# A change to a kernel

A Trainium2 kernel in Tile for eight cores. Each change is traced through the code before it is run; then its result is given, and at the end why.

## The inputs

From the reference program:

~~~python
D_MODEL = 1024
BATCH = 1
SEQ = 256
DEPTH = 1
HEAD_DIM = 64
FOX_HEADS = 8
NSA_HEADS = 8
NSA_KV_GROUPS = 2
NSA_HPG = NSA_HEADS // NSA_KV_GROUPS
FOX_WIDTH = FOX_HEADS * HEAD_DIM
NSA_WIDTH = NSA_HEADS * HEAD_DIM
NSA_KV_WIDTH = NSA_KV_GROUPS * HEAD_DIM
CMP_BLOCK = 32
CMP_STRIDE = 16
SEL_BLOCK = 64
SEL_TOPN = 16
WINDOW = 512
FOX_Q_BLOCK = 128
NSA_Q_BLOCK = 64
REL_BUCKETS = 32
REL_MAX_DIST = 128
N_EXPERTS = 32
TOP_K = 4
D_EXPERT = D_MODEL
SWIGLU_LIMIT = 7.0
SWIGLU_ALPHA = 1.702
MOE_BLOCK = 256
RMS_EPS = 1e-6
NEG = -1e30
BIG = 1e9
IN_SIZES = (FOX_WIDTH, FOX_WIDTH, FOX_WIDTH, FOX_HEADS, NSA_WIDTH,
            NSA_KV_WIDTH, NSA_KV_WIDTH, NSA_KV_WIDTH, NSA_KV_WIDTH, NSA_KV_WIDTH, NSA_KV_WIDTH,
            3 * NSA_HEADS, D_MODEL, D_MODEL)
IN_WIDTH = sum(IN_SIZES)
kernel_name = "hybrid_fox_nsa_moe_block"
_drawn_inputs = setup_float32
def setup_float32(seed: int = 0) -> dict:
    key = jax.random.key(0)
    ks = jax.random.split(key, 32)
    f32 = jnp.float32
    L, D, E, F = DEPTH, D_MODEL, N_EXPERTS, D_EXPERT
    def nrm(k, shape, s):
        return jax.random.normal(k, shape, f32) * s
    return {
        "x": nrm(ks[0], (BATCH, SEQ, D), 1.0),
        "c": nrm(ks[1], (BATCH, D), 1.0),
        "w_ada": nrm(ks[2], (L, D, 6 * D), 0.5 * D ** -0.5),
        "b_ada": nrm(ks[3], (L, 6 * D), 0.02),
        "g_mix_pre": 1.0 + nrm(ks[4], (L, D), 0.05),
        "g_mix_post": 1.0 + nrm(ks[5], (L, D), 0.05),
        "w_in": nrm(ks[6], (L, D, IN_WIDTH), D ** -0.5),
        "b_forget": jax.random.uniform(ks[7], (L, FOX_HEADS), f32, 3.0, 6.0),
        "pe_k": nrm(ks[8], (L, CMP_BLOCK, HEAD_DIM), 0.5),
        "pe_v": nrm(ks[9], (L, CMP_BLOCK, HEAD_DIM), 0.5),
        "w_cmp_k": nrm(ks[10], (L, CMP_BLOCK * HEAD_DIM, HEAD_DIM), (CMP_BLOCK * HEAD_DIM) ** -0.5),
        "w_cmp_v": nrm(ks[11], (L, CMP_BLOCK * HEAD_DIM, HEAD_DIM), (CMP_BLOCK * HEAD_DIM) ** -0.5),
        "w_fox_proj": nrm(ks[12], (L, FOX_WIDTH, D), FOX_WIDTH ** -0.5),
        "w_nsa_proj": nrm(ks[13], (L, NSA_WIDTH, D), NSA_WIDTH ** -0.5),
        "w_mix_out": nrm(ks[14], (L, D, D), D ** -0.5),
        "rel_bias": nrm(ks[15], (REL_BUCKETS, NSA_HEADS), 0.5),
        "g_ffn_pre": 1.0 + nrm(ks[16], (L, D), 0.05),
        "g_ffn_post": 1.0 + nrm(ks[17], (L, D), 0.05),
        "w_router": nrm(ks[18], (L, D, E), D ** -0.5),
        "b_router": nrm(ks[19], (L, E), 0.01),
        "w_gate": nrm(ks[20], (L, E, D, F), D ** -0.5),
        "b_gate": nrm(ks[21], (L, E, F), 0.01),
        "w_up": nrm(ks[22], (L, E, D, F), D ** -0.5),
        "b_up": nrm(ks[23], (L, E, F), 0.01),
        "w_down": nrm(ks[24], (L, E, F, D), F ** -0.5),
        "b_down": nrm(ks[25], (L, E, D), 0.01),
    }
def setup_float32(seed=0):
    import zlib
    import numpy as np
    out = dict(_drawn_inputs(seed))
    spreads = {}
    factors = {'pe_k': 8.0,
     'g_ffn_post': 4.176,
     'b_router': 3.065,
     'b_gate': 8.0,
     'b_up': 8.0,
     'b_down': 8.0}
    for name, (base, spread) in spreads.items():
        noise = np.random.default_rng([zlib.crc32(name.encode()), seed]).standard_normal(out[name].shape)
        drawn = base * np.exp(spread * noise) if base else spread * noise
        out[name] = __import__('jax').numpy.asarray(drawn.astype(out[name].dtype))
    for name, factor in factors.items():
        out[name] = (out[name] * factor).astype(out[name].dtype)
    return out
def setup_inputs():
    return {k: jnp.asarray(v).astype(jnp.bfloat16) for k, v in setup_float32(0).items()}
~~~

## The kernel

This version passes the check below. Parts that the changes do not touch are left out, as marked.

~~~python
import numpy as np
import ml_dtypes
import concourse.bass as bass
from concourse import mybir
# ... lines 5 to 10 stand in the diff
ALL8 = ("core_a", "core_b", "hbm")
GROUPS = [list(range(8))]
NEG = -1e30
def input_shard_spec():
    return {
        "w_ada": (None, None, ALL8),
        "b_ada": (None, ALL8),
        "b_forget": (None, ALL8),
        "w_fox_proj": (None, None, ALL8),
        "w_nsa_proj": (None, None, ALL8),
        "w_mix_out": (None, None, ALL8),
# ... lines 22 to 25 left out
        "b_gate": (None, ALL8, None),
        "b_up": (None, ALL8, None),
        "b_down": (None, ALL8, None),
    }
def _bf(a):
    return np.ascontiguousarray(np.asarray(a, np.float32).astype(ml_dtypes.bfloat16))
def _bucket(n):
    if n < 16:
        return n
    return min(31, 16 + int(np.log(n / 16.0) / np.log(8.0) * 16))
def _constants():
    i = np.arange(128)
    ident = (i[:, None] == i[None, :]).astype(np.float32)
    upper = (i[:, None] <= i[None, :]).astype(np.float32)
# ... lines 40 to 51 stand in the diff
        d = 255 - j
        if d >= 0:
            oh[_bucket(d), j] = 1.0
        else:
            oh[32, j] = NEG
# ... lines 57 to 65 stand in the diff
    w_in = ins["w_in"]
    cst_d = nc.inline_tensor(_constants(), name="cst_tab")
    oh_d = nc.inline_tensor(_onehot(), name="onehot_tab")
    toe_d = nc.dram_tensor("toeplitz_row", [1, 512], BF)
    keep = tc.alloc_tile_pool(name="keep", bufs=1)
    wring = tc.alloc_tile_pool(name="wring", bufs=5)
    work = tc.alloc_tile_pool(name="work", bufs=1)
    early = tc.alloc_tile_pool(name="early", bufs=1)
# ... lines 74 to 82 stand in the diff
    uo = cst[:, 128:384]
    upper = cst[:, 128:256]
# ... lines 85 to 111 stand in the diff
    wmg = early.tile([128, 8, 256], BF, name="wmg")
    r64 = pid * 64
    g64 = (pid // 4) * 64
# ... lines 115 to 179 stand in the diff
    V.memset(onesf[:], 1.0)
    def rstd_from(ss, o):
        S.activation(o, ss, ACT.Ln, bias=eps[0:o.shape[0], :], scale=1.0 / 1024.0)
# ... lines 183 to 188 stand in the diff
    S.activation(sg[:], psm[:, 0:8], ACT.Exp, scale=-1.0)
    V.tensor_scalar_add(sg[:], sg[:], 1.0)
    V.reciprocal(sg[:], sg[:])
    V.tensor_mul(sg[:], sg[:], psm[:, 0:8])
    chl = work.tile([128, 8, 2], BF, name="chl")
    V.tensor_copy(chl[:, :, 0], sg[:])
    V.tensor_sub(chl[:, :, 1], sg[:], chl[:, :, 0])
    junk = early.tile([128, 2, 1024], BF, name="junk")
    ssx = work.tile([128, 2], F32, name="ssx")
    S.activation(junk[:, 0, :], xt[:, 0, :], ACT.Square, accum_out=ssx[:, 0:1])
    V.scalar_tensor_tensor(junk[:, 1, :], xt[:, 1, :], 1.0, xt[:, 1, :], op0=ALU.mult, op1=ALU.mult, accum_out=ssx[:, 1:2])
# ... lines 200 to 202 left out
    pxt = [bank(4 + j, [128, 4, 256], BF, f"pxt{j}") for j in range(2)]
    for a in range(2):
        for k in range(8):
            T.transpose(pxt[k // 4][:, k % 4, 128 * a:128 * a + 128], xt[:, a, 128 * k:128 * k + 128], ident)
    prs = bank(2, [128, 256], F32, "prs")
    for a in range(2):
        T.matmul(prs[:, 128 * a:128 * a + 128], onesf[:], dg[:, a, :], start=True, stop=True)
    rsb = work.tile([128, 256], F32, name="rsb")
    rstd_from(prs[:], rsb[:])
    xnT = early.tile([128, 8, 256], F32, name="xnT")
    for j in range(2):
        V.tensor_mul(xnT[:, 4 * j:4 * j + 4, :], pxt[j][:], rsb[:].unsqueeze(1).to_broadcast([128, 4, 256]))
# ... lines 215 to 233 stand in the diff
        n = cc.remote_dma_broadcast_einops(ada[:], adao[:], remote_sem=rs, repeat="R p f -> S p R f")
        cc.wait_inc(rs, n, acquire=[ada[:]])
    adaf = ada[:].rearrange("p r f -> p (r f)")
    bm = work.tile([128, 2, 256], BF, name="bm")
    for a in range(2):
        src = toe_d[0, :]
        src = bass.AP(src.tensor, src.offset + 128 - 128 * a, [[1, 128], [1, 128 * (a + 1)]])
# ... lines 241 to 257 stand in the diff
    p2 = bank(4, [128, 2, 256], F32, "p2")
    for a in range(2):
        for k in range(8):
            T.matmul(pn[:, a, 0:196], hT[:, k, 128 * a:128 * a + 128], wn[:, k, :], start=(k == 0), stop=(k == 7))
    z = work.tile([128, 2], F32, name="z")
    V.tensor_scalar_add(z[:], pn[:, :, 192], bfg[:, 0:1])
    az = work.tile([128, 2], F32, name="az")
    V.scalar_tensor_tensor(az[:], z[:], -1.0, z[:], op0=ALU.mult, op1=ALU.max)
    S.activation(az[:], az[:], ACT.Exp, scale=-1.0)
    S.activation(az[:], az[:], ACT.Ln, bias=1.0)
    gts = work.tile([128, 2, 3], F32, name="gts")
    S.activation(gts[:], pn[:, :, 193:196], ACT.Exp, scale=-1.0)
    V.tensor_copy(vn[:, :, :, 0:64], pn[:, :, 0:192].rearrange("p a (m d) -> p a m d", m=3))
# ... lines 271 to 277 left out
    V.tensor_copy(nlb[:], nlh[:].rearrange("p a b -> p (a b)").unsqueeze(2).to_broadcast([128, 4, 128]))
    for k in range(8):
        T.matmul(p1[:, 0, :], wq[:, k, 0:128], hT[:, k, :], start=(k == 0), stop=(k == 7))
    S.mul(qT[:], p1[:, 0, :], 0.125)
    for k in range(8):
        T.matmul(p1[:, 1, :], wq[:, k, 128:256], hT[:, k, :], start=(k == 0), stop=(k == 7))
    V.tensor_copy(kT[:], p1[:, 1, :])
    for k in range(8):
        T.matmul(p2[64:128, 1, :], wq[:, k, 384:448], hT[:, k, :], start=(k == 0), stop=(k == 7))
    V.tensor_copy(wT[64:128, :], p2[64:128, 1, :])
    for k in range(8):
        T.matmul(p2[:, 0, :], wq[:, k, 256:384], hT[:, k, :], start=(k == 0), stop=(k == 7))
    S.copy(cT[:], p2[:, 0, :])
    gt = work.tile([128, 2, 4], F32, name="gt")
    V.memset(gt[:, :, 0:1], 1.0)
    V.tensor_scalar_add(gts[:], gts[:], 1.0)
    V.reciprocal(gt[:, :, 1:3], gts[:, :, 1:3])
    V.reciprocal(gt[:, :, 3:4], gts[:, :, 0:1])
    V.memset(gt[0:31, 0, 3:4], 0.0)
    COL = [slice(0, 128), slice(128, 384)]
    lg = [bank(m, [128, 384], F32, f"lg{m}") for m in range(3)]
    for m, kk in ((1, kT), (2, wT)):
        for b in range(2):
            q = qT[64:128, 128 * b:128 * b + 128]
            n = 128 * (b + 1)
            c0 = COL[b].start
            T.matmul(lg[m][:, c0:c0 + n], q, kk[64:128, 0:n], start=True, stop=False)
            T.matmul(lg[m][:, c0:c0 + n], flip, bm[:, b, 0:n], start=False, stop=True)
    for b in range(2):
        q = qT[0:64, 128 * b:128 * b + 128]
        L = lg[0]
        n = 128 * (b + 1)
        c0 = COL[b].start
        T.matmul(L[:, c0:c0 + n], q, kT[0:64, 0:n], start=True, stop=False)
        T.matmul(L[:, c0 + n - 128:c0 + n], ident, cmask, start=False, stop=False)
        for hl in range(2):
            T.matmul(L[:, c0:c0 + n], nlb[:, 2 * hl, :], uo[:, 0:n], start=False, stop=(hl == 1 and b == 0))
            if b == 1:
                T.matmul(L[:, c0 + 128:c0 + 256], nlb[:, 2 * hl + 1, :], upper, start=False, stop=(hl == 1))
# ... lines 317 to 376 stand in the diff
        for b in range(2):
            o = po[b][:, m, 0:65]
            T.matmul(o, pT[m][:, 128 * b:128 * b + 128], vn[:, 0, m, :], start=True, stop=(b == 0))
            if b:
                T.matmul(o, pT[m][:, 256:384], vn[:, 1, m, :], start=False, stop=True)
# ... lines 382 to 401 stand in the diff
        cc.wait_inc(rs, n, acquire=[oall[:]])
    mgs = work.tile([128, 2, 256], F32, name="mgs")
    S.activation(mgs[:], pmg[:], ACT.Exp, scale=-1.0)
    V.tensor_scalar_add(mgs[:], mgs[:], 1.0)
    V.reciprocal(mgs[:], mgs[:])
    pyf = [bank(3, [128, 256], F32, "pyf"), bank(2, [128, 256], F32, "pyn")]
    for s in range(2):
# ... lines 409 to 419 stand in the diff
        cc.wait_inc(rs, n, acquire=[mall[:]])
    xoT = keep.tile([128, 8, 32], F32, name="xoT")
    pxo = bank(4, [128, 8, 32], BF, "pxo")
    for k in range(8):
        T.transpose(pxo[:, k, :], xo[:, 128 * k:128 * k + 128], ident[0:32, 0:32])
    V.tensor_copy(xoT[:], pxo[:])
    pcol2 = bank(5, [128, 64], BF, "pcol2")
    T.transpose(pcol2[:], rows2[:], ident[0:64, 0:64])
    bgu = keep.tile([128, 64], F32, name="bgu")
# ... lines 429 to 431 left out
    V.tensor_mul(gg1[:], adaf[:, 16:24], cols[:, 8:16])
    a2 = work.tile([128, 8], F32, name="a2")
    V.scalar_tensor_tensor(a2[:], adaf[:, 32:40], 1.0, cols[:, 16:24], op0=ALU.add, op1=ALU.mult)
    gg2 = work.tile([128, 8], F32, name="gg2")
    V.tensor_mul(gg2[:], adaf[:, 40:48], cols[:, 24:32])
    wrf = work.tile([128, 8, 32], F32, name="wrf")
    V.tensor_copy(wrf[:], wrt[:])
    self32 = work.tile([8, 128], F32, name="self32")
    V.tensor_copy(self32[:], selq[0:8, :])
    blkf = keep.tile([128, 128], F32, name="blkf")
    V.tensor_copy(blkf[:], blk)
    pg = bank(7, [8, 128], F32, "pg")
# ... lines 444 to 446 left out
    pg2 = bank(7, [128, 128], F32, "pg2")
    T.matmul(pg2[:], self32[:], g2r[:], start=True, stop=True)
    gg2n = keep.tile([128, 128], F32, name="gg2n")
    V.tensor_copy(gg2n[:], pg2[:])
    pmx = bank(0, [128, 256], F32, "pmx")
    for k in range(8):
        T.matmul(pmx[:], wmx[:, k, :], mall[:, k, :], start=(k == 0), stop=(k == 7))
# ... lines 454 to 460 left out
    def bc_tok(t):
        return t.unsqueeze(2).to_broadcast([128, 8, 32])
    def bc_chunk(t):
        return t.unsqueeze(1).to_broadcast([128, 8, 32])
    sq = work.tile([128, 8, 32], BF, name="sq")
    pss = bank(1, [128, 32], F32, "pss")
    rs1 = work.tile([128, 32], F32, name="rs1")
    x2 = keep.tile([128, 8, 32], F32, name="x2")
    S.activation(sq[:], mo[:], ACT.Square)
    for k in range(8):
        T.matmul(pss[:], ones, sq[:, k, :], start=(k == 0), stop=(k == 7))
# ... lines 472 to 476 left out
    pss2 = bank(2, [128, 32], F32, "pss2")
# ... lines 478 to 480 left out
    for k in range(8):
        T.matmul(pss2[:], ones, sq2[:, k, :], start=(k == 0), stop=(k == 7))
# ... lines 483 to 487 left out
    S.copy(h2b[:], h2[:].rearrange("p q (a i) -> p a i q", a=2))
    plr = bank(5, [32, 32], F32, "plr")
    for k in range(8):
        T.matmul(plr[:], h2[:, k, :], wrf[:, k, :], start=(k == 0), stop=False)
    T.matmul(plr[:], ones[0:1, 0:32], brt[:], start=False, stop=True)
    ph = bank(6, [128, 2, 128], BF, "ph")
    for a in range(2):
        T.transpose(ph[:, a, :], h2b[:, a].rearrange("p i q -> p (i q)"), ident)
# ... lines 496 to 502 left out
    S.activation(er[:], lr[:], ACT.Exp, bias=nm0[:])
    h2n = work.tile([128, 2, 128], BF, name="h2n")
    S.copy(h2n[:], ph[:])
    em = work.tile([32, 32], F32, name="em")
    es = work.tile([32, 1], F32, name="es")
    V.scalar_tensor_tensor(em[:], lr[:], mx8[:, 3:4], er[:], op0=ALU.is_ge, op1=ALU.mult, accum_out=es[:])
# ... lines 509 to 511 left out
    h2all = keep.tile([128, 2, 1024], BF, name="h2all")
    wall = keep.tile([128, 2, 32], F32, name="wall")
    with tc.collective(replica_groups=GROUPS, shared_outs=[h2all[:], wall[:]], sems=2) as cc:
        s1, s2 = cc.sems
        n2 = cc.remote_dma_broadcast_einops(wall[:], wr[:], remote_sem=s2, repeat="R (a i) e -> S (R i) a e", sizes={"a": 2})
        n1 = 0
        for a in range(2):
            n1 += cc.remote_dma_broadcast_einops(h2all[:, a, :], h2n[:, a, :], remote_sem=s1, repeat="R (i q) d -> S (R i) (q d)", sizes={"q": 8})
        cc.wait_inc(s2, n2, acquire=[wall[:]])
        cc.wait_inc(s1, n1, acquire=[h2all[:]])
    pe2 = bank(4, [128, 2, 128], F32, "pe2")
# ... lines 523 to 526 left out
    x2n = keep.tile([128, 2, 128], F32, name="x2n")
    V.tensor_copy(x2n[:], pe2[:])
    ps.release()
    early.release()
    work.release()
    late = tc.alloc_tile_pool(name="late", bufs=1, reuse_waits="tile")
    wring2 = tc.alloc_tile_pool(name="wring2", bufs=2, reuse_waits="tile")
    for i in range(5, 7):
        load_expert(i, wring2)
    for i in range(7, 12):
        load_expert(i, wring)
    pm = tc.alloc_tile_pool(name="psM", bufs=1, space=bass.MemoryType.PSUM)
# ... lines 539 to 552 stand in the diff
    V.tensor_scalar(sl[:], w4[:], 0.0, None, op0=ALU.is_gt)
    prk = mbank(0, [128, 2, 4], F32, "prk")
    T.matmul(prk[:, 0, :], ustrict, sl[:, 0, :], start=True, stop=True)
    T.matmul(prk[:, 1, :], ones, sl[:, 0, :], start=True, stop=False)
    T.matmul(prk[:, 1, :], ustrict, sl[:, 1, :], start=False, stop=True)
# ... lines 558 to 595 stand in the diff
    wsl = late.tile([128, 2, 4], F32, name="wsl")
    w4t = late.tile([4, 2, 128], BF, name="w4t")
    PT = late.tile([128, 2, 4, 256], BF, name="PT")
    xgb = [late.tile([128, 8, 256], BF, name=f"xg{j}") for j in range(2)]
    def gather(e):
        xg = xgb[e % 2]
        for kk in range(4):
            px = mbank(kk % 2, [128, 2, 256], F32, "pgx")
# ... lines 604 to 615 stand in the diff
            for bl in range(2):
                first = True
                for a in range(2):
                    for hl in range(2):
# ... lines 620 to 626 stand in the diff
        V.tensor_copy(w4t[:], pwt[:])
    def transposes(e):
        ppt = mbank(6 + e % 2, [128, 2, 256], BF, "ppt")
        for bl in range(2):
            for a in range(2):
                T.transpose(ppt[:, bl, 128 * a:128 * a + 128], P[:, a, e, 128 * bl:128 * bl + 128], ident)
        V.tensor_copy(PT[:, :, e, :], ppt[:])
    def gate_up(e):
# ... lines 635 to 642 stand in the diff
            gs, us, th = gub[fp % 2]
            for w, p in ((wg, pgt), (wu, put)):
                for ff in range(2):
                    f = 2 * fp + ff
                    for k in range(8):
                        T.matmul(p[:, ff, :].shape_from_register(s1["T"]), w[:, k, 128 * f:128 * f + 128],
                                 xg[:, k, :].shape_from_register(s1["T"]), start=(k == 0), stop=(k == 7))
            for ff in range(2):
                f = 8 * e + 2 * fp + ff
                V.tensor_scalar(gs[:, ff, :].shape_from_register(s1["V"]), pgt[:, ff, :].shape_from_register(s1["V"]),
# ... lines 653 to 662 stand in the diff
        py = [mbank(4 + hf, [128, 512], F32, "pyd") for hf in range(2)]
        for k in range(8):
            for hf in range(2):
                T.matmul(py[hf][:], at[:, k, 0:128], wd[:, k, 512 * hf:512 * hf + 512], start=(k == 0), stop=(k == 7))
        S.activation(ys[:, e, 0, 0:512], py[0][:], ACT.Copy, scale=wsl[:, 0, e:e + 1])
        V.tensor_scalar_mul(ys[:, e, 0, 512:1024], py[1][:], wsl[:, 0, e:e + 1])
# ... lines 669 to 695 stand in the diff
    for a in range(2):
        for hf in range(2):
            pc_ = mbank(2 * a + hf, [128, 512], F32, f"pc_{a}{hf}")
            pq[a, hf] = pc_
# ... lines 700 to 706 stand in the diff
    down(3)
    down_past128(3)
    acc = late.tile([128, 2, 1024], BF, name="acc")
# ... lines 710 to 716 stand in the diff
            (V.tensor_copy if hf else S.copy)(acc[:, a, 512 * hf:512 * hf + 512], pc_[:])
    yr = late.tile([128, 2, 128], F32, name="yr")
    yrb = late.tile([128, 2, 128], BF, name="yrb")
    with tc.collective(replica_groups=GROUPS, shared_outs=[yrb[:]], shared_ins=[acc[:]], sems=1) as cc:
        (rs,) = cc.sems
        n = 0
        for a in range(2):
            n += cc.remote_dma_broadcast_einops(yrb[:, a, :], acc[:, a, :], remote_sem=rs, reduce="R (S i) (q d) -> S (i q) d", op=ALU.add, sizes={"q": 8})
        cc.wait_inc(rs, n, acquire=[yrb[:]], acquire_for_writing=[acc[:]])
    sy = late.tile([128, 2], F32, name="sy")
# ... lines 727 to 730 left out
    ry = late.tile([128, 2], F32, name="ry")
    rstd_from(psy[:], ry[:])
    for a in range(2):
        V.scalar_tensor_tensor(yr[:, a, :], yrb[:, a, :], ry[:, a:a + 1], gg2n[:], op0=ALU.mult, op1=ALU.mult)
    fo = late.tile([128, 2, 128], BF, name="fo")
    V.tensor_add(fo[:], yr[:], x2n[:])
    fall = late.tile([128, 2, 1024], BF, name="fall")
# ... lines 738 to 743 left out
    for a in range(2):
        dst = out[0, :, :].rearrange("(r a i) d -> a r i d", r=8, a=2)[a]
        for r in range(8):
            (SY if r % 2 else S).dma_start(out=dst[r], in_=fall[16 * r:16 * r + 16, a, :])
    pm.release()
    wring2.release()
    late.release()
    wring.release()
    keep.release()
~~~

## The check

Each version is built for the chip and then run in the instruction-level simulator with its race detector on. The run must end, and the outputs must be finite and agree with the reference within bounds. A version can fail by a data race, a semaphore race, a deadlock, NaN or inf, wrong values, a read of memory that it has not written, or a refusal by the build. The simulator fills memory that was never written with NaN and refuses most reads of bytes that still belong to an earlier tile. Tile gives a tile its slot at its first write; tiles of one tag take their slots in the order in which the code first writes them, while other ready work may be reordered; a deadlock over slots is found when the kernel is built. The race detector takes semaphore waits and drains, with what follows from them, as order. Queue order serves between TensorE's matmuls and transposes, except in the row-tile case below; on another engine it does not order a compute instruction's write after an earlier compute instruction's read, whatever the distance. It also counts as data races, when nothing orders them, two engines on one PSUM bank and 32-partition quadrant, reads included; two matmuls from different row tiles of one tiling mode into one bank and quadrant; and two Pool instructions in which different Q7 cores both read or both write the same 16 partitions, the cores being counted from each operand's start partition. A wait on an engine's compute instruction covers its earlier compute instructions. Most reads of SBUF or PSUM bytes last written under another tensor's name are refused, padding included.

## Change 1, to the kernel above

~~~diff
--- before.py
+++ after.py
@@ -5,6 +5,7 @@
 BF = mybir.dt.bfloat16
 F32 = mybir.dt.float32
 I32 = mybir.dt.int32
+F16 = mybir.dt.float16
 ACT = mybir.ActivationFunctionType
 ALU = mybir.AluOpType
 AX = mybir.AxisListType
@@ -40,12 +41,12 @@
     ustrict = (i[:, None] < i[None, :]).astype(np.float32)
     ones = np.ones((128, 128), np.float32)
     cmask = np.where(i[None, :] <= i[:, None], 0.0, NEG).astype(np.float32)
-    iota = np.broadcast_to(i[None, :], (128, 128)).astype(np.float32)
+    iota = np.broadcast_to(np.arange(256)[None, :], (128, 256)).astype(np.float32)
     blk = (i[:, None] // 8 == i[None, :] // 8).astype(np.float32)
     sel = np.zeros((128, 128), np.float32)
     for q in range(8):
         sel[q, q::8] = 1.0
-    return _bf(np.concatenate([ident, upper, ones, ustrict, cmask, iota, blk, sel, ident[::-1]], axis=1))
+    return _bf(np.concatenate([ident, upper, ones, ustrict, cmask, blk, sel, ident[::-1], iota], axis=1))
 def _onehot():
     oh = np.zeros((33, 511), np.float32)
     for j in range(511):
@@ -57,9 +58,9 @@
     return _bf(oh)
 def kernel(tc, ins, outs):
     nc = tc.nc
-    ET = mybir.EngineType
-    with tc.manual_schedule(engines={ET.PE, ET.Activation, ET.DVE, ET.SP, ET.Pool}):
+    with tc.manual_schedule(engines={ET.PE, ET.Activation, ET.DVE, ET.SP}):
         _kernel(tc, nc, ins, outs)
+ET = mybir.EngineType
 def _kernel(tc, nc, ins, outs):
     out = outs[0]
     V, S, G, T, SY = nc.vector, nc.scalar, nc.gpsimd, nc.tensor, nc.sync
@@ -74,9 +75,22 @@
     ps = tc.alloc_tile_pool(name="ps", bufs=1, space=bass.MemoryType.PSUM)
     def bank(i, shape, dt, name):
         return ps.tile(shape, dt, name=name, tag=f"b{i}")
+    flight = []
+    def sp_load(o, i, cost):
+        d = SY.dma_start(out=o, in_=i)
+        flight.append((d, cost))
+        tot = 0.0
+        for p, c in reversed(flight):
+            tot += c
+            if tot > 4.2 and p is not d:
+                tc.add_manual_dep(
+                    d.ins, p.ins.name,
+                    mybir.DependencyInfo(mybir.DependencyClass.Sync, mybir.DependencyReason.DATA),
+                    reason="bounded queue")
+                break
     crow = early.tile([8, 128], BF, name="crow")
-    SY.dma_start(out=crow[:], in_=ins["c"][0, :].rearrange("(c p) -> c p", p=128))
-    cst = keep.tile([128, 1152], BF, name="cst")
+    sp_load(crow[:], ins["c"][0, :].rearrange("(c p) -> c p", p=128), 0.1)
+    cst = keep.tile([128, 1280], BF, name="cst")
     S.dma_start(out=cst[:, 0:128], in_=cst_d[:, 0:128])
     S.preload_act_table_set("natural_log_exp_and_others")
     ident = cst[:, 0:128]
@@ -85,27 +99,31 @@
     ones = cst[:, 256:384]
     ustrict = cst[:, 384:512]
     cmask = cst[:, 512:640]
-    iota = cst[:, 640:768]
-    blk = cst[:, 768:896]
-    selq = cst[:, 896:1024]
-    flip = cst[:, 1024:1152]
+    blk = cst[:, 640:768]
+    selq = cst[:, 768:896]
+    flip = cst[:, 896:1024]
+    iota = cst[:, 1024:1280]
     xt = early.tile([128, 2, 1024], BF, name="xt")
     for a in range(2):
-        SY.dma_start(out=xt[:, a, :], in_=ins["x"][0, 128 * a:128 * a + 128, :])
+        sp_load(xt[:, a, :], ins["x"][0, 128 * a:128 * a + 128, :], 0.8)
     wada = early.tile([128, 8, 768], BF, name="wada")
     for h in range(4):
-        SY.dma_start(
-            out=wada[:, 2 * h:2 * h + 2, :],
-            in_=ins["w_ada"][0, 256 * h:256 * h + 256, :].rearrange("(c p) f -> p c f", p=128))
+        sp_load(wada[:, 2 * h:2 * h + 2, :],
+                ins["w_ada"][0, 256 * h:256 * h + 256, :].rearrange("(c p) f -> p c f", p=128), 1.2)
     rows1 = early.tile([38, 128], BF, name="rows1")
+    G.dma_start(out=rows1[32:38, :], in_=ins["b_ada"][0, :].rearrange("(c p) -> c p", p=128))
     for k, nm in enumerate(("g_mix_pre", "g_mix_post", "g_ffn_pre", "g_ffn_post")):
         G.dma_start(out=rows1[8 * k:8 * k + 8, :], in_=ins[nm][0, :].rearrange("(c p) -> c p", p=128))
-    G.dma_start(out=rows1[32:38, :], in_=ins["b_ada"][0, :].rearrange("(c p) -> c p", p=128))
     oh = early.tile([33, 511], BF, name="oh")
     S.dma_start(out=oh[:], in_=oh_d[:, :])
     rb = early.tile([33, 1], BF, name="rb")
     V.memset(rb[:], 1.0)
     S.dma_start(out=rb[0:32, :], in_=ins["rel_bias"][:, :])
+    bfg = early.tile([128, 1], BF, name="bfg")
+    G.dma_start(out=bfg[:], in_=ins["b_forget"][:, :].to_broadcast([128, 1]))
+    pe = early.tile([32, 128], BF, name="pe")
+    G.dma_start(out=pe[:, 0:64], in_=ins["pe_k"][0, :, :])
+    G.dma_start(out=pe[:, 64:128], in_=ins["pe_v"][0, :, :])
     pid = nc.partition_id()
     wq = early.tile([128, 8, 448], BF, name="wq")
     wn = early.tile([128, 8, 196], BF, name="wn")
@@ -115,65 +133,56 @@
     def wcol(off, n):
         return w_in[0, :, bass.ds(off, n)].rearrange("(c p) f -> p c f", p=128)
     with nc.allow_non_contiguous_dma(reason="one column"):
-        SY.dma_start(out=wn[:, :, 192:193], in_=wcol(pid + 1536, 1))
-    SY.dma_start(out=wn[:, :, 193:196], in_=wcol(pid * 3 + 2824, 3))
-    SY.dma_start(out=wn[:, :, 0:64], in_=wcol(r64 + 1024, 64))
-    SY.dma_start(out=wn[:, :, 64:128], in_=wcol(g64 + 2440, 64))
-    SY.dma_start(out=wn[:, :, 128:192], in_=wcol(g64 + 2696, 64))
-    SY.dma_start(out=wq[:, :, 0:64], in_=wcol(r64, 64))
-    SY.dma_start(out=wq[:, :, 64:128], in_=wcol(r64 + 1544, 64))
-    SY.dma_start(out=wq[:, :, 128:192], in_=wcol(r64 + 512, 64))
-    SY.dma_start(out=wq[:, :, 192:256], in_=wcol(g64 + 2312, 64))
-    SY.dma_start(out=wq[:, :, 384:448], in_=wcol(g64 + 2568, 64))
-    SY.dma_start(out=wq[:, :, 256:320], in_=wcol(g64 + 2056, 64))
-    SY.dma_start(out=wq[:, :, 320:384], in_=wcol(g64 + 2184, 64))
-    S.dma_start(out=cst[:, 128:1152], in_=cst_d[:, 128:1152])
-    bfg = early.tile([128, 1], BF, name="bfg")
-    S.dma_start(out=bfg[:], in_=ins["b_forget"][:, :].to_broadcast([128, 1]))
-    pe = early.tile([32, 128], BF, name="pe")
-    S.dma_start(out=pe[:, 0:64], in_=ins["pe_k"][0, :, :])
-    S.dma_start(out=pe[:, 64:128], in_=ins["pe_v"][0, :, :])
+        sp_load(wn[:, :, 192:193], wcol(pid + 1536, 1), 0.45)
+    sp_load(wn[:, :, 193:196], wcol(pid * 3 + 2824, 3), 0.45)
+    sp_load(wn[:, :, 0:64], wcol(r64 + 1024, 64), 0.73)
+    sp_load(wn[:, :, 64:128], wcol(g64 + 2440, 64), 0.73)
+    sp_load(wn[:, :, 128:192], wcol(g64 + 2696, 64), 0.73)
+    sp_load(wq[:, :, 0:64], wcol(r64, 64), 0.73)
+    sp_load(wq[:, :, 64:128], wcol(r64 + 1544, 64), 0.73)
+    sp_load(wq[:, :, 128:192], wcol(r64 + 512, 64), 0.73)
+    sp_load(wq[:, :, 192:256], wcol(g64 + 2312, 64), 0.73)
+    sp_load(wq[:, :, 384:448], wcol(g64 + 2568, 64), 0.73)
+    sp_load(wq[:, :, 256:320], wcol(g64 + 2056, 64), 0.73)
+    sp_load(wq[:, :, 320:384], wcol(g64 + 2184, 64), 0.73)
+    sp_load(cst[:, 128:1280], cst_d[:, 128:1280], 0.9)
     wc = early.tile([128, 32, 128], BF, name="wc")
     G.memset(wc[0:64, :, 0:64], 0.0)
     G.memset(wc[64:128, :, 64:128], 0.0)
-    SY.dma_start(out=wc[0:64, :, 64:128], in_=ins["w_cmp_k"][0, :, :].rearrange("(j d) e -> d j e", d=64))
-    SY.dma_start(out=wc[64:128, :, 0:64], in_=ins["w_cmp_v"][0, :, :].rearrange("(j d) e -> d j e", d=64))
-    SY.dma_start(out=wmg[:, :, 0:128], in_=wcol(pid * 128 + 2848, 128))
-    SY.dma_start(out=wmg[:, :, 128:256], in_=wcol(pid * 128 + 3872, 128))
+    sp_load(wc[0:64, :, 64:128], ins["w_cmp_k"][0, :, :].rearrange("(j d) e -> d j e", d=64), 1.46)
+    sp_load(wc[64:128, :, 0:64], ins["w_cmp_v"][0, :, :].rearrange("(j d) e -> d j e", d=64), 1.46)
+    sp_load(wmg[:, :, 0:128], wcol(pid * 128 + 2848, 128), 1.46)
+    sp_load(wmg[:, :, 128:256], wcol(pid * 128 + 3872, 128), 1.46)
     wfn = early.tile([128, 8, 128], BF, name="wfn")
-    SY.dma_start(out=wfn[0:64], in_=ins["w_fox_proj"][0, :, :].rearrange("(h d) f -> d h f", d=64))
-    SY.dma_start(out=wfn[64:128], in_=ins["w_nsa_proj"][0, :, :].rearrange("(h d) f -> d h f", d=64))
+    sp_load(wfn[0:64], ins["w_fox_proj"][0, :, :].rearrange("(h d) f -> d h f", d=64), 0.73)
+    sp_load(wfn[64:128], ins["w_nsa_proj"][0, :, :].rearrange("(h d) f -> d h f", d=64), 0.73)
     wmx = early.tile([128, 8, 128], BF, name="wmx")
-    SY.dma_start(out=wmx[:], in_=ins["w_mix_out"][0, :, :].rearrange("(c p) f -> p c f", p=128))
+    sp_load(wmx[:], ins["w_mix_out"][0, :, :].rearrange("(c p) f -> p c f", p=128), 1.46)
     xo = early.tile([32, 1024], BF, name="xo")
-    SY.dma_start(out=xo[:], in_=ins["x"][0, bass.ds(pid * 32, 32), :])
+    sp_load(xo[:], ins["x"][0, bass.ds(pid * 32, 32), :], 0.2)
     wrt = early.tile([128, 8, 32], BF, name="wrt")
-    SY.dma_start(out=wrt[:], in_=ins["w_router"][0, :, :].rearrange("(c p) e -> p c e", p=128))
+    sp_load(wrt[:], ins["w_router"][0, :, :].rearrange("(c p) e -> p c e", p=128), 0.45)
     brt = early.tile([1, 32], BF, name="brt")
-    SY.dma_start(out=brt[:], in_=ins["b_router"][:, :])
+    sp_load(brt[:], ins["b_router"][:, :], 0.1)
     rows2 = early.tile([64, 128], BF, name="rows2")
-    SY.dma_start(out=rows2[0:32, :], in_=ins["b_gate"][0, :, :].rearrange("e (c p) -> (e c) p", p=128))
-    SY.dma_start(out=rows2[32:64, :], in_=ins["b_up"][0, :, :].rearrange("e (c p) -> (e c) p", p=128))
+    sp_load(rows2[0:32, :], ins["b_gate"][0, :, :].rearrange("e (c p) -> (e c) p", p=128), 0.1)
+    sp_load(rows2[32:64, :], ins["b_up"][0, :, :].rearrange("e (c p) -> (e c) p", p=128), 0.1)
     bdn = keep.tile([4, 1024], BF, name="bdn")
-    SY.dma_start(out=bdn[:], in_=ins["b_down"][0, :, :])
+    sp_load(bdn[:], ins["b_down"][0, :, :], 0.1)
     wexp = []
     worder = [(e, nm) for e in range(4) for nm in ("w_gate", "w_up", "w_down")]
-    pieces = []
-    DEPTH = 5
     def load_expert(i, pool):
         e, nm = worder[i]
         w = pool.tile([128, 8, 1024], BF, name="wexp", tag="wexp")
         for k in range(8):
-            d = SY.dma_start(out=w[:, k, :], in_=ins[nm][0, e, 128 * k:128 * k + 128, :])
-            if len(pieces) >= DEPTH:
-                tc.add_manual_dep(
-                    d.ins, pieces[-DEPTH].ins.name,
-                    mybir.DependencyInfo(mybir.DependencyClass.Sync, mybir.DependencyReason.DATA),
-                    reason="bounded queue")
-            pieces.append(d)
+            sp_load(w[:, k, :], ins[nm][0, e, 128 * k:128 * k + 128, :], 0.8)
         wexp.append(w)
     for i in range(5):
         load_expert(i, wring)
+    gub = [[keep.tile([128, 2, 256], BF, name=f"gub{j}_{v}") for v in range(3)] for j in range(2)]
+    for j in range(2):
+        for v in range(3):
+            V.memset(gub[j][v][:], 0.0)
     eps = keep.tile([128, 1], F32, name="eps")
     V.memset(eps[:], 1e-6)
     onesf = work.tile([128, 128], F32, name="onesf")
@@ -183,6 +192,8 @@
         S.activation(o, o, ACT.Exp, scale=-0.5)
     identf = keep.tile([128, 128], F32, name="identf")
     V.tensor_copy(identf[:], ident)
+    identh = work.tile([128, 128], F16, name="identh")
+    V.tensor_copy(identh[:], ident)
     psm = bank(0, [128, 160], BF, "psm")
     T.transpose(psm[:, 0:8], crow[:], ident[0:8, 0:8])
     sg = work.tile([128, 8], F32, name="sg")
@@ -215,19 +226,19 @@
     T.transpose(psm[:, 8:46], rows1[:], ident[0:38, 0:38])
     cols = keep.tile([128, 38], F32, name="cols")
     V.tensor_copy(cols[:], psm[:, 8:46])
+    pada = bank(1, [128, 6, 2], F32, "pada")
+    for k in range(8):
+        for m in range(6):
+            T.matmul(pada[:, m, :], wada[:, k, 128 * m:128 * m + 128], chl[:, k, :], start=(k == 0 and m == 0), stop=(k == 7), skip_group_check=True)
+    adao = work.tile([128, 6], F32, name="adao")
+    V.tensor_add(adao[:], pada[:, :, 0], cols[:, 32:38])
+    V.tensor_add(adao[:], adao[:], pada[:, :, 1])
     ptz = bank(3, [1, 511], F32, "ptz")
     T.matmul(ptz[:], rb[:], oh[:], start=True, stop=True)
     tzr = work.tile([1, 512], BF, name="tzr")
     V.memset(tzr[:], 0.0)
     V.tensor_copy(tzr[:, 0:511], ptz[:])
     G.dma_start(out=toe_d[:, :], in_=tzr[:])
-    pada = bank(1, [128, 6, 2], F32, "pada")
-    for k in range(8):
-        for m in range(6):
-            T.matmul(pada[:, m, :], wada[:, k, 128 * m:128 * m + 128], chl[:, k, :], start=(k == 0 and m == 0), stop=(k == 7), skip_group_check=True)
-    adao = work.tile([128, 6], F32, name="adao")
-    V.tensor_add(adao[:], pada[:, :, 0], cols[:, 32:38])
-    V.tensor_add(adao[:], adao[:], pada[:, :, 1])
     ada = keep.tile([128, 8, 6], F32, name="ada")
     with tc.collective(replica_groups=GROUPS, shared_outs=[ada[:]], sems=1) as cc:
         (rs,) = cc.sems
@@ -241,17 +252,17 @@
         G.dma_start(out=bm[:, a, 0:128 * (a + 1)], in_=src)
     a1 = work.tile([128, 8], F32, name="a1")
     V.scalar_tensor_tensor(a1[:], adaf[:, 8:16], 1.0, cols[:, 0:8], op0=ALU.add, op1=ALU.mult)
-    hT = early.tile([128, 8, 256], BF, name="hT")
+    hT = early.tile([128, 8, 256], F16, name="hT")
     for k in range(8):
         if k % 2 == 0:
             V.tensor_scalar(hT[:, k, :], xnT[:, k, :], a1[:, k:k + 1], adaf[:, k:k + 1], op0=ALU.mult, op1=ALU.add)
         else:
             S.activation(hT[:, k, :], xnT[:, k, :], ACT.Identity, scale=a1[:, k:k + 1], bias=adaf[:, k:k + 1])
-    qT = work.tile([128, 256], BF, name="qT")
-    kT = work.tile([128, 256], BF, name="kT")
-    cT = work.tile([128, 256], BF, name="cT")
-    wT = work.tile([128, 256], BF, name="wT")
-    vn = work.tile([128, 2, 3, 65], BF, name="vn")
+    qT = work.tile([128, 256], F16, name="qT")
+    kT = work.tile([128, 256], F16, name="kT")
+    cT = work.tile([128, 256], F16, name="cT")
+    wT = work.tile([128, 256], F16, name="wT")
+    vn = work.tile([128, 2, 3, 65], F16, name="vn")
     V.memset(vn[:, :, :, 64:65], 1.0)
     pn = bank(6, [128, 2, 256], F32, "pn")
     p1 = bank(7, [128, 2, 256], F32, "p1")
@@ -317,60 +328,57 @@
     ppe = bank(5, [128, 32], BF, "ppe")
     T.transpose(ppe[:], pe[:], ident[0:32, 0:32])
     pet = work.tile([128, 32], BF, name="pet")
-    S.copy(pet[:], ppe[:])
+    V.tensor_copy(pet[:], ppe[:])
     pc = bank(3, [128, 32], F32, "pc")
     for j in range(32):
-        T.matmul(pc[:, 16:17], wc[:, j, :], pet[:, j:j + 1], start=(j == 0), stop=(j == 31))
-    pec = work.tile([128, 1], F32, name="pec")
-    S.copy(pec[:], pc[:, 16:17])
-    pcc = bank(5, [128, 16], F32, "pcc")
+        T.matmul(pc[:, 0:15], wc[:, j, :], cT[:, j:j + 225:16], start=(j == 0), stop=(j == 31))
+    pcp = bank(5, [128, 1], F32, "pcp")
     for j in range(32):
-        T.matmul(pcc[:, 0:15], wc[:, j, :], cT[:, j:j + 225:16], start=(j == 0), stop=(j == 31))
+        T.matmul(pcp[:], wc[:, j, :], pet[:, j:j + 1], start=(j == 0), stop=(j == 31))
     nmx = work.tile([128, 2, 4], F32, name="nmx")
-    pb = [work.tile([128, 384], BF, name=f"pb{m}") for m in range(3)]
-    def softmax(m, b):
-        V.tensor_reduce(nmx[:, b, m:m + 1], lg[m][:, COL[b]], AX.X, ALU.max, negate=True)
-        S.activation(pb[m][:, COL[b]], lg[m][:, COL[b]], ACT.Exp, bias=nmx[:, b, m:m + 1])
-    for b in range(2):
-        softmax(1, b)
-    ckv = work.tile([128, 16], BF, name="ckv")
-    V.tensor_scalar_add(ckv[:, 0:15], pcc[:, 0:15], pec[:, 0:1])
-    pvc = bank(4, [16, 64], BF, "pvc")
-    T.transpose(pvc[0:15, :], ckv[0:64, 0:15], ident[0:64, 0:64])
-    vc = work.tile([16, 65], BF, name="vc")
-    V.memset(vc[:, 64:65], 1.0)
+    pb = [work.tile([128, 384], F16, name=f"pb{m}") for m in range(3)]
     bmc = work.tile([128, 16], BF, name="bmc")
     V.memset(bmc[:], NEG)
     V.tensor_copy(bmc[:, 0:7], bm[:, 0, 31:128:16])
-    for b in range(2):
-        softmax(2, b)
+    for m in (1, 2, 0):
+        for b in range(2):
+            V.tensor_reduce(nmx[:, b, m:m + 1], lg[m][:, COL[b]], AX.X, ALU.max, negate=True)
+        for b in range(2):
+            S.activation(pb[m][:, COL[b]], lg[m][:, COL[b]], ACT.Exp, bias=nmx[:, b, m:m + 1])
+    pec = work.tile([128, 1], F32, name="pec")
+    V.tensor_copy(pec[:], pcp[:])
+    ckv = work.tile([128, 16], F16, name="ckv")
+    V.tensor_scalar_add(ckv[:, 0:15], pc[:, 0:15], pec[:, 0:1])
+    pvc = bank(4, [16, 64], F16, "pvc")
+    T.transpose(pvc[0:15, :], ckv[0:64, 0:15], identh[0:64, 0:64])
+    vc = work.tile([16, 65], F16, name="vc")
+    V.memset(vc[:, 64:65], 1.0)
     V.tensor_copy(vc[0:15, 0:64], pvc[0:15, :])
-    for b in range(2):
-        softmax(0, b)
     lc = bank(3, [128, 2, 16], F32, "lc")
     for b in range(2):
         q = qT[64:128, 128 * b:128 * b + 128]
         T.matmul(lc[:, b, 0:15], q, ckv[64:128, 0:15], start=True, stop=False)
         T.matmul(lc[:, b, 0:15], flip, bm[:, 1, 31:256:16] if b else bmc[:, 0:15], start=False, stop=True)
-    pcb = work.tile([128, 2, 16], BF, name="pcb")
+    pcb = work.tile([128, 2, 16], F16, name="pcb")
     for b in range(2):
         V.tensor_reduce(nmx[:, b, 3:4], lc[:, b, 0:15], AX.X, ALU.max, negate=True)
+    for b in range(2):
         S.activation(pcb[:, b, 0:15], lc[:, b, 0:15], ACT.Exp, bias=nmx[:, b, 3:4])
     pmg = bank(6, [128, 2, 256], F32, "pmg")
     for s in range(2):
         for k in range(8):
             T.matmul(pmg[:, s, :], wmg[:, k, 128 * s:128 * s + 128], hT[:, k, :], start=(k == 0), stop=(k == 7))
-    ppA = bank(4, [128, 2, 384], BF, "ppA")
-    ppB = bank(5, [128, 2, 384], BF, "ppB")
+    ppA = bank(4, [128, 2, 384], F16, "ppA")
+    ppB = bank(5, [128, 2, 384], F16, "ppB")
     dstp = {1: ppA[:, 0, :], 2: ppA[:, 1, :], 0: ppB[:, 0, :]}
-    pT = [work.tile([128, 384], BF, name=f"pT{m}") for m in range(3)]
+    pT = [work.tile([128, 384], F16, name=f"pT{m}") for m in range(3)]
     for m in (1, 2, 0):
         for j in range(3):
-            T.transpose(dstp[m][:, 128 * j:128 * j + 128], pb[m][:, 128 * j:128 * j + 128], ident)
-        V.tensor_copy(pT[m][:], dstp[m])
-    for b in range(2):
-        T.transpose(ppB[0:15, 1, 128 * b:128 * b + 128], pcb[:, b, 0:15], ident)
-    pcT = work.tile([16, 256], BF, name="pcT")
+            T.transpose(dstp[m][:, 128 * j:128 * j + 128], pb[m][:, 128 * j:128 * j + 128], identh[:])
+        (S.copy if m == 2 else V.tensor_copy)(pT[m][:], dstp[m])
+    for b in range(2):
+        T.transpose(ppB[0:15, 1, 128 * b:128 * b + 128], pcb[:, b, 0:15], identh[:])
+    pcT = work.tile([16, 256], F16, name="pcT")
     S.copy(pcT[0:15, :], ppB[0:15, 1, 0:256])
     po = [bank(1 + b, [128, 4, 66], F32, f"po{b}") for b in range(2)]
     for m in (1, 2, 0):
@@ -382,20 +390,25 @@
     for b in range(2):
         T.matmul(po[b][:, 3, 0:65], pcT[0:15, 128 * b:128 * b + 128], vc[0:15, :], start=True, stop=True)
     rg = work.tile([128, 2, 4], F32, name="rg")
-    on = work.tile([128, 2, 128], BF, name="on")
+    on = work.tile([128, 2, 128], F16, name="on")
     ot = work.tile([128, 2, 64], F32, name="ot")
-    pot = bank(0, [128, 2, 128], BF, "pot")
+    pot = bank(0, [128, 2, 128], F16, "pot")
     for b in range(2):
         V.reciprocal(rg[:, b, :], po[b][:, :, 64])
-        V.tensor_mul(rg[:, b, :], rg[:, b, :], gt[:, b, :])
+    V.tensor_mul(rg[:], rg[:], gt[:])
+    for b in range(2):
         S.activation(on[:, b, 0:64], po[b][:, 0, 0:64], ACT.Copy, scale=rg[:, b, 0:1])
+    for b in range(2):
         V.tensor_scalar_mul(ot[:, b, :], po[b][:, 1, 0:64], rg[:, b, 1:2])
+    for b in range(2):
         V.scalar_tensor_tensor(ot[:, b, :], po[b][:, 2, 0:64], rg[:, b, 2:3], ot[:, b, :], op0=ALU.mult, op1=ALU.add)
+    for b in range(2):
         V.scalar_tensor_tensor(on[:, b, 64:128], po[b][:, 3, 0:64], rg[:, b, 3:4], ot[:, b, :], op0=ALU.mult, op1=ALU.add)
-        T.transpose(pot[:, b, :], on[:, b, :], ident)
-    ob = work.tile([128, 256], BF, name="ob")
+    for b in range(2):
+        T.transpose(pot[:, b, :], on[:, b, :], identh[:])
+    ob = work.tile([128, 256], F16, name="ob")
     V.tensor_copy(ob[:], pot[:].rearrange("p b q -> p (b q)"))
-    oall = work.tile([128, 8, 256], BF, name="oall")
+    oall = work.tile([128, 8, 256], F16, name="oall")
     with tc.collective(replica_groups=GROUPS, shared_outs=[oall[:]], sems=1) as cc:
         (rs,) = cc.sems
         n = cc.remote_dma_broadcast_einops(oall[:], ob[:], remote_sem=rs, repeat="R p f -> S p R f")
@@ -409,11 +422,11 @@
         for h in range(8):
             T.matmul(pyf[s][:], wfn[64 * s:64 * s + 64, h, :], oall[64 * s:64 * s + 64, h, :], start=(h == 0), stop=(h == 7))
     m1 = work.tile([128, 2, 256], F32, name="m1")
-    mb = work.tile([128, 256], BF, name="mb")
+    mb = work.tile([128, 256], F16, name="mb")
     for s in range(2):
         V.tensor_mul(m1[:, s, :], pyf[s][:], mgs[:, s, :])
     V.tensor_add(mb[:], m1[:, 0, :], m1[:, 1, :])
-    mall = work.tile([128, 8, 256], BF, name="mall")
+    mall = work.tile([128, 8, 256], F16, name="mall")
     with tc.collective(replica_groups=GROUPS, shared_outs=[mall[:]], sems=1) as cc:
         (rs,) = cc.sems
         n = cc.remote_dma_broadcast_einops(mall[:], mb[:], remote_sem=rs, repeat="R p f -> S p R f")
@@ -539,14 +552,8 @@
     def mbank(i, shape, dt, name):
         return pm.tile(shape, dt, name=name, tag=f"m{i}")
     actT = [late.tile([128, 8, 256], BF, name=f"actT{j}") for j in range(2)]
-    gub = [[late.tile([128, 2, 256], BF, name=f"gub{j}_{v}") for v in range(3)] for j in range(2)]
     ys = late.tile([128, 4, 2, 1024], BF, name="ys")
-    for j in range(2):
-        V.memset(actT[j][:], 0.0)
-        for v in range(3):
-            V.memset(gub[j][v][:], 0.0)
-    G.memset(ys[:, :, 1, :], 0.0)
-    S.preload_act_table(ACT.Tanh)
+    S.preload_act_table(ACT.Sigmoid)
     w4 = late.tile([128, 2, 4], F32, name="w4")
     V.tensor_copy(w4[:], wall[:, :, bass.ds(pid * 4, 4)])
     sl = late.tile([128, 2, 4], BF, name="sl")
@@ -558,38 +565,32 @@
     pcn = mbank(1, [128, 4], F32, "pcn")
     for a in range(2):
         T.matmul(pcn[:], ones, sl[:, a, :], start=(a == 0), stop=(a == 1))
-    cnt = late.tile([1, 8], I32, name="cnt")
-    cnf = late.tile([1, 8], F32, name="cnf")
-    V.tensor_scalar_max(cnf[:, 0:4], pcn[0:1, :], 1.0)
-    V.tensor_scalar(cnf[:, 4:8], cnf[:, 0:4], 128.5, 511.0, op0=ALU.is_gt, op1=ALU.mult)
-    V.tensor_scalar_add(cnf[:, 4:8], cnf[:, 4:8], 1.0)
-    V.tensor_copy(cnt[:], cnf[:])
+    cnt = late.tile([1, 4], I32, name="cnt")
+    V.tensor_scalar_max(cnt[:], pcn[0:1, :], 1.0)
     rk = late.tile([128, 2, 4], F32, name="rk")
     V.scalar_tensor_tensor(rk[:], prk[:], 1.0, sl[:], op0=ALU.add, op1=ALU.mult)
     V.tensor_scalar_add(rk[:], rk[:], -1.0)
-    iota2 = late.tile([128, 256], F32, name="iota2")
-    V.tensor_copy(iota2[:, 0:128], iota)
-    V.tensor_scalar_add(iota2[:, 128:256], iota, 128.0)
     P = late.tile([128, 2, 4, 256], BF, name="P")
+    def onehot(e):
+        for a in range(2):
+            V.tensor_scalar(P[:, a, e, :], iota, rk[:, a, e:e + 1], None, op0=ALU.is_equal)
+    _, nreg = nc.values_load_multi_w_load_instructions(
+        cnt[0:1, 0:4], engines=[ET.PE, ET.DVE, ET.Activation], min_val=1, max_val=256, skip_runtime_bounds_check_because="a count of 256 tokens, at least one")
+    onehot(0)
     shp = {}
-    for eng, key in ((T, "T"), (V, "V"), (S, "S")):
-        for e in range(4):
-            nreg = eng.value_load(cnt[0:1, e:e + 1], min_val=1, max_val=256)
-            r1 = eng.shape_register(2 * e)
-            shp[key, e, 1] = r1
-            eng.move_shape([r1], [[(1, nreg)]])
+    def shapes(e):
+        for eng, key in ((T, "T"), (V, "V"), (S, "S")):
+            r = [eng.shape_register(3 * e + j) for j in range(3)]
+            past = ((nreg[e] - 1) // 128) * 511 + 1
             if key == "T":
-                oreg = eng.value_load(cnt[0:1, 4 + e:5 + e], min_val=1, max_val=512)
-                r2 = eng.shape_register(2 * e + 1)
-                eng.move_shape([r2], [[(1, oreg)]])
-                shp[key, e, 2] = r2
+                eng.move_shape([r[0], r[2]], [[(1, nreg[e])], [(1, past)]])
+            elif key == "V":
+                eng.move_shape([r[0], r[1], r[2]], [[(1, nreg[e])], [(1, nreg[e]), (256, 2)], [(1, past)]])
             else:
-                r2 = eng.shape_register(2 * e + 1)
-                eng.move_shape([r2], [[(256, 2), (1, nreg)]])
-                shp[key, e, 2] = r2
-    for e in range(4):
-        for a in range(2):
-            V.tensor_scalar(P[:, a, e, :], iota2[:], rk[:, a, e:e + 1], None, op0=ALU.is_equal)
+                eng.move_shape([r[0], r[1]], [[(1, nreg[e])], [(1, nreg[e]), (256, 2)]])
+            shp[key, e] = r
+    shapes(0)
+    onehot(1)
     w4b = late.tile([128, 2, 2, 4], BF, name="w4b")
     V.tensor_copy(w4b[:, 0], w4[:])
     V.tensor_sub(w4b[:, 1], w4[:], w4b[:, 0])
@@ -604,12 +605,12 @@
             for k2 in range(2):
                 k = 2 * kk + k2
                 for a in range(2):
-                    T.matmul(px[:, k2, :].shape_from_register(shp["T", e, 1]), h2all[:, a, 128 * k:128 * k + 128],
-                             P[:, a, e, :].shape_from_register(shp["T", e, 1]), start=(a == 0), stop=(a == 1))
+                    T.matmul(px[:, k2, :].shape_from_register(shp["T", e][0]), h2all[:, a, 128 * k:128 * k + 128],
+                             P[:, a, e, :].shape_from_register(shp["T", e][0]), start=(a == 0), stop=(a == 1))
             if kk % 2:
-                V.tensor_copy(xg[:, 2 * kk:2 * kk + 2, :].shape_from_register(shp["V", e, 2]), px[:].shape_from_register(shp["V", e, 2]))
+                V.tensor_copy(xg[:, 2 * kk:2 * kk + 2, :].shape_from_register(shp["V", e][1]), px[:].shape_from_register(shp["V", e][1]))
             else:
-                S.activation(xg[:, 2 * kk:2 * kk + 2, :].shape_from_register(shp["S", e, 2]), px[:].shape_from_register(shp["S", e, 2]), ACT.Copy)
+                S.activation(xg[:, 2 * kk:2 * kk + 2, :].shape_from_register(shp["S", e][1]), px[:].shape_from_register(shp["S", e][1]), ACT.Copy)
     def slots():
         pws = mbank(6, [128, 2, 4], F32, "pws")
         for e in range(4):
@@ -620,7 +621,7 @@
                         T.matmul(pws[:, bl, e:e + 1], P[:, a, e, 128 * bl:128 * bl + 128], w4b[:, hl, a, e:e + 1],
                                  start=first, stop=(a == 1 and hl == 1))
                         first = False
-        V.tensor_scalar_mul(wsl[:], pws[:], 0.5)
+            V.tensor_copy(wsl[:], pws[:])
         pwt = mbank(7, [4, 2, 128], F32, "pwt")
         for a in range(2):
             T.transpose(pwt[:, a, :], w4[:, a, :], identf[:])
@@ -635,8 +636,8 @@
         wg, wu = wexp[3 * e:3 * e + 2]
         xg = xgb[e % 2]
         at = actT[e % 2]
-        s1 = {k: shp[k, e, 1] for k in "TVS"}
-        s2 = {k: shp[k, e, 2] for k in "VS"}
+        s1 = {k: shp[k, e][0] for k in "TVS"}
+        s2 = {k: shp[k, e][1] for k in "VS"}
         for fp in range(4):
             pgt = mbank(fp % 2, [128, 2, 256], F32, "pgt")
             put = mbank(2 + fp % 2, [128, 2, 256], F32, "put")
@@ -653,10 +654,10 @@
                                 bgu[:, f:f + 1], 7.0, op0=ALU.add, op1=ALU.min)
                 S.activation(us[:, ff, :].shape_from_register(s1["S"]), put[:, ff, :].shape_from_register(s1["S"]),
                              ACT.Identity, bias=bgu[:, 32 + f:33 + f])
-            S.activation(th[:].shape_from_register(s2["S"]), gs[:].shape_from_register(s2["S"]), ACT.Tanh, scale=0.851)
+            S.activation(th[:].shape_from_register(s2["S"]), gs[:].shape_from_register(s2["S"]), ACT.Sigmoid, scale=1.702)
             V.tensor_scalar(us[:].shape_from_register(s2["V"]), us[:].shape_from_register(s2["V"]), 8.0, -6.0, op0=ALU.min, op1=ALU.max)
             V.tensor_mul(us[:], us[:], gs[:])
-            V.scalar_tensor_tensor(at[:, 2 * fp:2 * fp + 2, :], th[:], 1.0, us[:], op0=ALU.add, op1=ALU.mult)
+            V.tensor_mul(at[:, 2 * fp:2 * fp + 2, :], th[:], us[:])
     def down(e):
         wd = wexp[3 * e + 2]
         at = actT[e % 2]
@@ -669,27 +670,25 @@
     def down_past128(e):
         wd = wexp[3 * e + 2]
         at = actT[e % 2]
-        sh = shp["T", e, 2]
+        sh = shp["T", e][2]
         for hf in range(2):
             py = mbank(6 + hf, [128, 512], F32, "pyo")
             for k in range(8):
                 T.matmul(py[:].shape_from_register(sh), at[:, k, 128:256], wd[:, k, 512 * hf:512 * hf + 512].shape_from_register(sh),
                          start=(k == 0), stop=(k == 7))
-            V.tensor_scalar_mul(ys[:, e, 1, 512 * hf:512 * hf + 512].shape_from_register(shv[e]), py[:].shape_from_register(shv[e]), wsl[:, 1, e:e + 1])
-    shv = []
-    for e in range(4):
-        oreg = V.value_load(cnt[0:1, 4 + e:5 + e], min_val=1, max_val=512)
-        r = V.shape_register(8 + e)
-        V.move_shape([r], [[(1, oreg)]])
-        shv.append(r)
+            V.tensor_scalar_mul(ys[:, e, 1, 512 * hf:512 * hf + 512].shape_from_register(shp["V", e][2]), py[:].shape_from_register(shp["V", e][2]), wsl[:, 1, e:e + 1])
     gather(0)
-    slots()
-    for e in range(4):
-        transposes(e)
     for e in range(4):
         gate_up(e)
+        if e == 0:
+            onehot(2)
+            onehot(3)
+            slots()
         if e < 3:
+            shapes(e + 1)
             gather(e + 1)
+        transposes(e)
+        if e < 3:
             down(e)
             down_past128(e)
     pq = {}
@@ -700,7 +699,7 @@
             T.matmul(pc_[:], w4t[:, a, :], bdn[:, 512 * hf:512 * hf + 512], start=True, stop=False)
             for e in range(3):
                 T.matmul(pc_[:], PT[:, 0, e, 128 * a:128 * a + 128], ys[:, e, 0, 512 * hf:512 * hf + 512], start=False, stop=False)
-                sh = shp["T", e, 2]
+                sh = shp["T", e][2]
                 T.matmul(pc_[:].shape_from_register(sh), PT[:, 1, e, 128 * a:128 * a + 128],
                          ys[:, e, 1, 512 * hf:512 * hf + 512].shape_from_register(sh), start=False, stop=False)
     S.preload_act_table_set("natural_log_exp_and_others")
@@ -710,7 +709,7 @@
     for a in range(2):
         for hf in range(2):
             pc_ = pq[a, hf]
-            sh = shp["T", 3, 2]
+            sh = shp["T", 3][2]
             T.matmul(pc_[:].shape_from_register(sh), PT[:, 1, 3, 128 * a:128 * a + 128],
                      ys[:, 3, 1, 512 * hf:512 * hf + 512].shape_from_register(sh), start=False, stop=False)
             T.matmul(pc_[:], PT[:, 0, 3, 128 * a:128 * a + 128], ys[:, 3, 0, 512 * hf:512 * hf + 512], start=False, stop=True)
~~~

### Trace

**Step 1. The hunks in order.**
- Header: `F16` is added. The constant table becomes 1280 columns, with `iota` 256 wide and last.
- `ET.Pool` leaves the manual schedule, and `ET` becomes a module name.
- `sp_load` wraps the SP loads and adds a bounded-queue dependency. `cst` becomes [128,1280] and its slices move. `bfg` and `pe` go to the Pool queue.
- `gub` moves from `late` to `keep` and is zeroed early. `identh` (F16) is added.
- `pada`/`adao` go ahead of `ptz`/`tzr`.
- `hT, qT, kT, cT, wT, vn, pb, ckv, vc, pcb, pT, pcT, on, ob, oall, mb, mall` become F16, with the PSUM tiles `pvc, ppA, ppB, pot`.
- Compression: `pc` (bank 3) holds the blocks and `pcp` (bank 5) the position term. The softmaxes and output sums are regrouped.
- MoE: the memsets of `actT` and `ys[:, :, 1, :]` go. Tanh becomes Sigmoid. Counts load once for three engines, and `shapes(e)` builds registers per expert.
- `slots()` loses the 0.5, and its copy to `wsl` changes. `slots`, `onehot(2)`, `onehot(3)` and `transposes` move into the expert loop.

**Step 2. Constants.** The concat order is ident 0, upper 128, ones 256, ustrict 384, cmask 512, blk 640, sel 768, flip 896, iota 1024 to 1280. The slices `blk = cst[:, 640:768]`, `selq = cst[:, 768:896]`, `flip = cst[:, 896:1024]` and `iota = cst[:, 1024:1280]` match. The loads `cst[:, 0:128]` and `cst[:, 128:1280]` cover every column. Integers to 255 are exact in bf16. `ET` is read only when `kernel` is called, after the module line has run.

**Step 3. Can `sp_load` make a cycle?** Each new DMA depends on an earlier entry of `flight` (`p is not d`), so the edges point backwards. First trips: crow 0.1, then xt 0.9 and 1.7, no edge. With wada the sums are 2.9, 4.1, then at the third piece 1.2+1.2+1.2+0.8=4.4, so it depends on the second xt piece. A late trip with 0.8 pieces: the sixth from the end gives 4.8, so the edge reaches five back. All point to earlier DMAs on the same queue. The `wring` slots are reused only by loads 7 to 11. No cycle appears.

**Step 4. Pool out of the manual schedule.** Does the `toe_d` write still come before its read? The write is `G.dma_start(out=toe_d[:, :], in_=tzr[:])` and the read builds an AP on the same tensor handle. These two DMAs on one queue, a write and then a read of `toe_d`, are not ordered by the queue, so the order must come from Tile's dependency tracking; whether that tracks the raw DRAM tensor is not printed here. This stays a small risk.

**Step 5. F16 operands.** Transposes such as `T.transpose(pvc[0:15, :], ckv[0:64, 0:15], identh[0:64, 0:64])` pair F16 in, F16 identity and F16 out, and the Trainium skill's PSUM page says transposes write the input dtype uncast. The products pair bf16 weights with F16 `hT`, `cT`, `oall`, `mall`, all 2-byte; the Trainium skill does not say that such a pair is refused. The -1e30 masks stay in bf16 (`cmask`, `bmc`, `bm`). Exponentials are at most 1, so F16 does not overflow there. `identh` is written from `ident` before use.

**Step 6. Banks of the compression.** Bank 5 goes `ppe`, `pcp`, `ppB`; `ppe` is read into `pet` before the `pcp` matmuls use it. Bank 3 goes `ptz`, `pc`, `lc`; `ckv` reads `pc` before `lc`'s first write. `pc[:, 0:15]` is all that is read. `pec` is written before `ckv` uses it. Order within each tag agrees with the reads.

**Step 7. Removed memsets.** `at[:, 2 * fp:2 * fp + 2, :]` is written in full by `V.tensor_mul(at[...], th[:], us[:])`, and fp 0..3 covers 8 chunks. `th`, `us`, `gs` were zeroed in full when `gub` was made, so columns past the count are finite. For `ys[:, e, 1, :]`, past = ((n-1)//128)*511+1: n=1 gives 1, n=128 gives 1, n=129 and 256 give 512. The V write uses `shp["V", e][2]` and the combining matmuls `shp["T", e][2]`, the same value, so only written columns are read. T register 1 is never set and never used. Register numbers reach 11.

**Step 8. Order in the expert loop.** `onehot(0)`, `onehot(1)` precede the gathers of 0 and 1; `onehot(2)`, `onehot(3)` run after `gate_up(0)` and ahead of `slots()`, which reads all four experts of `P`. `shapes(e + 1)` precedes `gather(e + 1)`. `transposes(e)` runs for all four before the combine. `down(0)` reads `wsl` after `slots()`. The scale is right too: 0.5(1+tanh(0.851x)) is sigmoid(1.702x), so dropping 0.5 balances.

**Step 9. Inside `slots()`: is `pws` whole when it is copied?** The allocation `pws = mbank(6, [128, 2, 4], F32, "pws")` and `for e in range(4):` stand at eight spaces. The new line `V.tensor_copy(wsl[:], pws[:])` stands at twelve, level with `for bl in range(2):`, so it is in the body of `for e`; the removed line stood at eight, after the loop.

Trip e=0: the matmuls write `pws[:, bl, e:e + 1]`, that is columns [0,0] and [1,0], bytes 0 to 3 and 16 to 19 of each partition. The copy then reads all eight floats. Bytes 4 to 15 and 20 to 31 have no writer under the name `pws`. Trip e=1 still lacks columns 2 and 3, and e=2 lacks column 3. Only e=3 finds all eight written.

**Step 10. Could something else have filled those bytes?** `slots()` runs once, after `gate_up(0)`. Before it, `psM` uses `mbank(0)` to `mbank(3)` for `prk`, `pcn`, `pgx`, `pgt`, `put`; the first printed use of tag m6 is `pws` itself, as `transposes(0)` and `down_past128(0)` come later. No memset touches `pws`. A start=True matmul clears bits and not data, by the Trainium skill's PSUM page, so the missing columns are not filled. They hold bytes of an earlier `ps` tile or none at all. Either is a refused read under the check. Neither the counts nor the schedule matter: the copy depends on trip 0's matmuls, and trip 1's matmul on the same bank comes after the copy as a write after a read. The final `wsl` would have been right, but the read at e=0 comes first.

**Step 11. Space.** `keep` grows by 6144+256 bytes, `work` by 256, while `late` loses `gub` and `iota2`. The total cannot be formed with lines left out; the printed tiles stay more than 5 KiB below the limit.

**Step 12. Weighing.** The certain fault is the copy inside `for e` in `slots()`, which at e=0 reads six of eight columns of `pws` that nothing has written under that name. It is met on every schedule. Behind it are the `toe_d` order that Step 4 left open and a possible builder refusal of mixed 2-byte operands, both only possible. The forecast is that the run stops at that read.

Verdict before the run: it reads memory that it has not written, or goes out of bounds (chance of passing: 4 in 100).

### Result

The version read memory that it had not written, or went out of bounds.

~~~text
concourse.bass_interp.WorkerFailure: Worker process crashed during simulation: 1 (exit code 1), 2 (exit code 1), 3 (exit code 1), 4 (exit code 1), 5 (exit code 1), 6 (exit code 1), 7 (exit code 1), 8 (exit code 1)
Worker 1 raised RuntimeError: Attempt to read data for psum tensor pws_1179 (id: 50) accessed memory that's potentially conflicting with
- pss_749 (line 77, id: 31)
(The other workers' errors are in this exception's `raised`, and on stderr.)
~~~

## Trying a fix

Steps 9 and 10 found this. Tensor pws_1179 is the tile of slots(), and pss_749 is the earlier [128, 32] tile in bank 1 of ps whose bytes lie under it. The copy indented into the expert loop reads all eight columns when only expert 0's two are written; it belongs after the loop.

~~~diff
--- before.py
+++ after.py
@@ -622,5 +622,5 @@
                                  start=first, stop=(a == 1 and hl == 1))
                         first = False
-            V.tensor_copy(wsl[:], pws[:])
+        V.tensor_copy(wsl[:], pws[:])
         pwt = mbank(7, [4, 2, 128], F32, "pwt")
         for a in range(2):
~~~

After the loop all eight columns of pws are written, so the one copy reads only its own tensor's bytes and wsl is whole before down(0). No tile or byte is added. What the early stop may have hidden remains: the past-128 reads of ys under run-time shapes, and the values that the F16 operands give. The traced counts agree, so a pass is likely. Chance of passing: 86 in 100.

The patched version passed the check.

The pass confirms that one copy of `pws` after the expert loop is enough. It also shows that the `toe_d` order, the F16 operands and the run-time shapes of `ys` stop neither the build nor the simulator; the patched version was not run on a chip. The patch cures the fault, adds no order and gives up no part of the change. The printed code shows no other place to mend.

## Why change 1 failed

The rule that decides is the check's: most reads of SBUF or PSUM bytes last written under another tensor's name are refused, this copy's among them, even where a later write would make the result right. Before the change, `V.tensor_scalar_mul(wsl[:], pws[:], 0.5)` stood after the loop, so its single read met a full tile.

By the code, a chip would likely suffer no wrong result: the copy after trip 3 rewrites all of `wsl` with complete sums, and `down` first reads `wsl` after `slots()`.

The trace in hindsight. The forecast was right. Step 9 decided it, by placing the copy in the body of `for e` and counting the columns that trip 0 had written; Step 10 excluded any earlier writer under the name `pws` and foresaw "bytes of an earlier `ps` tile". Step 11 gives its margin for the printed tiles alone and shows no sum; the left-out lines keep the total open. Step 4 left the `toe_d` order open and Step 5 the mixed bf16 and F16 operands. The patched version keeps both, so the build and the simulator accept them; that settles nothing about the chip.

To carry over. When a change moves, re-indents or replaces a read of a tile that a loop fills piece by piece, check from the first trip at which the read runs that every element it reads has already been written under that tile's name.
